# A change to a kernel

A Trainium2 kernel in raw Bass. Each change is traced through the code before it is run; then its result is given, and at the end why.

## The inputs

From the reference program:

~~~python
D_MODEL = 1024
BATCH = 1
SEQ = 512
DEPTH = 1
DEC_BATCH = 8
DEC_SEQ = 1
PAST_LEN = 4096
PAGE_SIZE = 128
D_RNN = D_MODEL
RG_BLOCKS = 16
RG_BW = D_RNN // RG_BLOCKS
CONV_W = 4
RG_C = 8.0
GLA_HEADS = 4
GLA_DK = D_MODEL // 2
GLA_DV = D_MODEL
GLA_DKH = GLA_DK // GLA_HEADS
GLA_DVH = GLA_DV // GLA_HEADS
GLA_RANK = 16
GLA_TAU = 16.0
GLA_CHUNK = 64
N_GROUPS = 4
EXP_PER_GROUP = 8
N_EXPERTS = N_GROUPS * EXP_PER_GROUP
D_EXPERT = 512
TOP_K = 2
MOE_BLOCK = 128
ALPHA = (2.0 * DEPTH) ** 0.25
BETA = (8.0 * DEPTH) ** -0.25
LN_EPS = 1e-5
RMS_EPS = 1e-6
N_IN = 2 * D_RNN + 2 * GLA_DK + 2 * GLA_DV + GLA_RANK + 2 * D_MODEL
kernel_name = 'hawk_gla_hiermoe_deepnorm_adaln_step'
F32 = jnp.float32
~~~

The reference program's inputs, by name, type and shape:

~~~text
x_prompt: float32 [1, 512, 1024]
x_sample: float32 [8, 1, 1024]
state_conv: float32 [1, 8, 3, 1024]
state_rglru: float32 [1, 8, 1024]
state_gla: float32 [1, 8, 4, 128, 256]
c_prompt: float32 [1, 1024]
c_sample: float32 [8, 1024]
w_mod: float32 [1, 1024, 6144]
b_mod: float32 [1, 6144]
w_in: float32 [1, 1024, 7184]
b_in: float32 [1, 7184]
conv_w: float32 [1, 4, 1024]
conv_b: float32 [1, 1024]
rg_wa: float32 [1, 16, 64, 64]
rg_ba: float32 [1, 1024]
rg_wx: float32 [1, 16, 64, 64]
rg_bx: float32 [1, 1024]
rg_lambda: float32 [1, 1024]
gla_wa2: float32 [1, 16, 512]
gla_ba: float32 [1, 512]
gla_norm_g: float32 [1, 256]
p_a: float32 [1, 1024, 1024]
p_b: float32 [1, 1024, 1024]
w_o: float32 [1, 1024, 1024]
ln1_g: float32 [1, 1024]
ln1_b: float32 [1, 1024]
w_grp: float32 [1, 1024, 4]
b_grp: float32 [1, 4]
w_exp: float32 [1, 1024, 32]
b_exp: float32 [1, 32]
we_gate: float32 [1, 32, 1024, 512]
we_up: float32 [1, 32, 1024, 512]
we_down: float32 [1, 32, 512, 1024]
ln2_g: float32 [1, 1024]
ln2_b: float32 [1, 1024]
~~~

## The kernel

This version passes the check below. Parts that the changes do not touch are left out, as marked.

~~~python
from contextlib import ExitStack
import concourse.bass as bass
from concourse import mybir
F32 = mybir.dt.float32
I32 = mybir.dt.int32
ACT = mybir.ActivationFunctionType
ALU = mybir.AluOpType
AX = mybir.AxisListType.X
P = 128
D = 1024
KD = D // P
T = 512
NS = 8
NT = T + NS
HALF = NT // 2
TILES = 5
CONV = 4
HEADS = 4
DKH = 128
DVH = 256
CH = 64
NCH = T // CH
RANK = 16
TAU = 16.0
NG = 4
EPG = 8
NE = NG * EPG
DE = 512
CAP = 64
PAIRS = 2 * NT
NBLK = 48
TW = NBLK + 2
SPLITS = 9
OOB = 1 << 20
ALPHA = 2.0 ** 0.25
LN_EPS = 1e-5
RMS_EPS = 1e-6
BIG = 1e30
WT = KD * 512
R_C = 0
R_CONVST = 9
R_H0 = 33
R_CONVW = 41
R_CONVB = 45
R_BA = 46
R_BX = 47
R_LAM = 48
R_BIN = 49
R_MISC = 56
ROWS = 57
# ... lines 51 to 78 left out
JOBS = plan_jobs()
INDEX = {job: n for n, job in enumerate(JOBS)}
WTILES = ([("w_mod", m * 512) for m in range(12)]
# ... lines 82 to 85 left out
MOD_TILES = 12
def ring_slot(t):
    return t % 3 if t < MOD_TILES else t % 2
def ring_plan():
    last, turns, plan = {}, {}, []
    for t in range(len(WTILES)):
        s = ring_slot(t)
        turns[s] = turns.get(s, 0) + 1
        plan.append((s, last.get(s), turns[s]))
        last[s] = t
    return plan
RING = ring_plan()
def build(nc, t, outs):
    (y_prompt, y_sample, new_conv_p, new_rg_p, new_gla_p, new_conv_s, new_rg_s, new_gla_s) = outs
    hf_dram = nc.dram_tensor("hf_scratch", (NT, D), F32, kind="Internal").ap()
    table_dram = nc.dram_tensor("table_scratch", (CAP * TW, 2), I32, kind="Internal").ap()
    pair_dram = nc.dram_tensor("pair_scratch", (PAIRS, D), F32, kind="Internal").ap()
    with ExitStack() as ctx:
        sem_names = {}
        def sem(name):
            sem_names[name] = ctx.enter_context(nc.semaphore(name))
            return sem_names[name]
        MEM = 53100
        mem = ctx.enter_context(nc.sbuf_tensor("mem", [P, MEM], F32))
        ps = ctx.enter_context(nc.psum_tensor("ps", [P, 8, 512], F32))
        def area(at, *shape):
            n = 1
            for s in shape:
                n *= s
            v = mem[:, at:at + n]
            if len(shape) == 2:
                v = v.rearrange("p (a b) -> p a b", b=shape[1])
            if len(shape) == 3:
                v = v.rearrange("p (a b c) -> p a b c", b=shape[1], c=shape[2])
            return v
        ring = [area(s * WT, KD, 512) for s in range(6)]
        B = 3 * WT
        hT = area(B, KD, NT)
        O = area(B + 4160, KD, NT)
        TB = B + 8320
# ... lines 126 to 132 left out
        A = area(A0, KD, NT)
        Q = area(A0 + 4160, KD, NT)
        Z0 = A0 + 8320
        Z = area(Z0, KD, NT)
        L = area(Z0, HEADS, NT)
        K2 = area(Z0 + 2080, HEADS, NT)
        EX = area(TB, HEADS, NT)
# ... lines 140 to 144 left out
        S = [area(Z0, HEADS, DVH), area(Z0 + 1040, HEADS, DVH)]
# ... lines 146 to 156 left out
        xT = [area(Z0 + 512 * j, KD, CAP) for j in range(2)]
        sg = [area(Z0 + 1024 + 512 * j, DE) for j in range(2)]
        act = [area(Z0 + 2048 + 512 * j, DE) for j in range(2)]
        acT = [area(Z0 + 3072 + 256 * j, 4, CAP) for j in range(2)]
# ... lines 161 to 165 left out
        small = [Z0 + 4160]
        def keep(*shape):
            n = 1
            for s in shape:
                n *= s
            v = area(small[0], *shape)
            small[0] += n
            assert small[0] <= MEM, small[0]
            return v
        ident = keep(P)
        ones = keep(P)
# ... lines 177 to 180 left out
        cs = keep(KD, 9)
        modT = keep(16, 9)
        alpha_w = keep(KD, RANK)
        route_w = keep(KD, NG + NE)
        route_b = keep(NG + NE)
        lam = keep(6, 8)
        rl = keep(KD, 11)
        hl = keep(KD, 9)
        tmp8 = keep(4, 8)
        qs = keep(HEADS, NS)
        ela = keep(HEADS, NS)
        dec = keep(HEADS, NCH)
        bt = keep(HEADS, NCH)
        stats = keep(2, 6)
        mv = keep(4)
        wpair = keep(TILES, 2)
        wa2 = area(2 * WT + 2048, 512)
        al = area(2 * WT + 2560, NT)
        scan_mask = area(2 * WT + 3080, NT)
        v_samp = area(2 * WT, D)
        v_samp = keep(D)
        rt = [TB]
        def rtmp(*shape):
            n = 1
            for s in shape:
                n *= s
            v = area(rt[0], *shape)
            rt[0] += n
            assert rt[0] <= TB + 3968
            return v
        LG = rtmp(TILES, NG + NE)
        j4 = rtmp(NG)
        j32 = rtmp(NE)
        m64 = rtmp(SPLITS)
        g_eq = rtmp(TILES, NG)
        g_e = rtmp(TILES, NG)
        g_m = rtmp(12, TILES)
        ml = rtmp(TILES, NE)
        e_eq = rtmp(TILES, NE)
        OH = rtmp(TILES, 2, NE)
        M = rtmp(TILES, NE)
        rank = rtmp(TILES, NE)
        cnt = rtmp(4, NE)
        many = rtmp(NE, SPLITS)
        prod = rtmp(TILES, 2, NE)
        r1 = rtmp(TILES, 2)
        b1 = rtmp(TILES, 2)
        q1 = rtmp(TILES, 2)
        ge = rtmp(TILES * 2, SPLITS - 1)
        blk_f = rtmp(NBLK)
        iota_i = rtmp(64)
        addr_f = rtmp(TILES, 2)
        addr_i = keep(TILES, 2).bitcast(I32)
        payload = keep(TILES, 2, 2).bitcast(I32)
        blk_i = keep(NBLK + 1).bitcast(I32)
        idx = area(Z0 + 3584, TW, 2).bitcast(I32)
        gidx = [area(Z0 + 3700 + j, 1).bitcast(I32) for j in range(2)]
        sidx = [area(Z0 + 3702 + j, 1).bitcast(I32) for j in range(2)]
        oobt = area(2 * WT, TW * 2).bitcast(I32)
        outrow = area(2 * WT + 1024, 2, D)
        job_done = sem("job_done")
        slot_free = [sem(f"slot_free{s}") for s in range(3)]
# ... lines 243 to 254 left out
        dve_step = sem("dve_step")
# ... lines 256 to 310 left out
        m_ready = sem("m_ready")
        iotas = sem("iotas")
        addr_ready = sem("addr_ready")
        table_clear = sem("table_clear")
        oob_ready = sem("oob_ready")
        table_filled = sem("table_filled")
        blocks_ready = sem("blocks_ready")
        pair = lambda name: [sem(f"{name}{j}") for j in range(2)]
        we_in = [sem(f"we_in{s}") for s in range(6)]
        xg_clear = sem("xg_clear")
        idx_copied = sem("idx_copied")
        xg_in = pair("xg_in")
        moved = pair("moved")
        xt_done = pair("xt_done")
        xT_ready = pair("xT_ready")
        gu_done = pair("gu_done")
        sg_ready = pair("sg_ready")
        act_ready = pair("act_ready")
        tr_done = pair("tr_done")
        acT_ready = pair("acT_ready")
        dn_done = pair("dn_done")
        y_ready = pair("y_ready")
        started = sem("started")
        scattered = sem("scattered")
        pe_turns = sem("pe_turns")
        pool_turns = sem("pool_turns")
        ln2_in = sem("ln2_in")
        yp_in = [sem(f"yp_in{i}") for i in range(TILES)]
        yw_ready = sem("yw_ready")
        fin_q = sem("fin_q")
        fin_a = sem("fin_a")
        norm_ready = sem("norm_ready")
        y_out_ready = sem("y_out_ready")
        out_sem = sem("out_sem")
        STARTS_AT_ONE = [s for l in (xt_done, xT_ready, gu_done, act_ready, tr_done, acT_ready, dn_done, y_ready)
                         for s in l]
        def rows(i):
            return P if i < 4 else NS
        def slot_banks(job):
            s = 2 * (INDEX[job] % 3)
            return ps[:, s:s + 2, :]
        def two_halves(job):
            return slot_banks(job)[:, :, 0:HALF]
        def halves(v):
            return v.rearrange("p (h n) -> p h n", h=2)
        def await_job(eng, job):
            eng.wait_ge(job_done, INDEX[job] + 1)
        def freed(job):
            return slot_free[INDEX[job] % 3]
        block = ctx.enter_context(nc.Block())
        @block.sync
        def _(sp):
            sp.dma_start(x_tok[0:NS, 4, :], t["x_sample"].rearrange("b o d -> (b o) d")).then_inc(x_in, 16)
            sp.dma_start(x_tok[:, 0:4, :], t["x_prompt"][0].rearrange("(i p) d -> p i d", p=P)).then_inc(x_in, 16)
            def load_tile(n):
                name, col = WTILES[n]
                s, before, _ = RING[n]
                if before is not None:
                    sp.wait_ge(w_used, before + 1)
                sp.dma_start(ring[s], t[name][0][:, col:col + 512].rearrange("(k p) n -> p k n", p=P))\
                  .then_inc(w_in_slot[s], 16)
            for n in range(MOD_TILES + 8):
                load_tile(n)
            def load_state(b):
                if b >= 2:
                    sp.wait_ge(st_out[b % 2], 16 * (b // 2))
                    sp.wait_ge(job_done, INDEX[("os", b - 2)] + 1)
                else:
                    sp.wait_ge(job_done, INDEX[("kt", 3)] + 1)
                    sp.wait_ge(kt_ready, 1)
                sp.dma_start(st[b % 2], t["state_gla"][0, b].rearrange("h k v -> k h v")).then_inc(st_in[b % 2], 16)
# ... lines 382 to 396 left out
            sp.wait_ge(outs_ready, 2)
            sp.dma_start(new_rg_p[0], outrow[0:1, 1, :]).then_inc(out_sem, 16)
            sp.dma_start(new_rg_s[0], outrow[1:9, 1, :]).then_inc(out_sem, 16)
            for i in range(TILES):
                sp.wait_ge(hf_ready, i + 1)
                sp.dma_start(hf_dram[i * P:i * P + rows(i), :], hf[i % 2][0:rows(i), :]).then_inc(hf_out[i % 2], 16)
            sp.wait_ge(blocks_ready, 1)
            sp.wait_ge(started, 1)
            n = sp.value_load(blk_i[0:1, NBLK:NBLK + 1], min_val=0, max_val=NBLK)
            sp.wait_ge(out_sem, 16 * 4)
            with sp.Fori(0, NBLK // 2) as i:
                for j in range(2):
                    with sp.If(n > i * 2 + j):
                        e = sp.value_load(blk_i[0:1, bass.ds(i * 2 + j, 1)], min_val=0, max_val=NE - 1)
                        sp.wait_ge(gu_done[j], i + 1)
                        for s, w in ((0, "we_gate"), (1, "we_up")):
                            sp.dma_start(ring[3 * j + s], t[w][0, bass.ds(e, 1)].rearrange("o (p k) n -> p (o k) n", p=P))\
                              .then_inc(we_in[3 * j + s], 16)
                        sp.wait_ge(dn_done[j], i + 1)
                        if j == 1:
                            sp.wait_ge(addr_ready, 1)
                        sp.dma_start(ring[3 * j + 2].rearrange("p k n -> p (k n)"),
                                     t["we_down"][0, bass.ds(e, 1)].rearrange("o (p k) n -> p (o k n)", p=P))\
                          .then_inc(we_in[3 * j + 2], 16)
            sp.wait_ge(scattered, 1)
            for i in range(TILES):
                r = rows(i)
                sp.dma_start(yp[i][0:r], pair_dram[2 * P * i:2 * P * i + 2 * r, :].rearrange("(p k) d -> p k d", k=2))\
                  .then_inc(yp_in[i], 16)
            for v, name in enumerate(("ln2_g", "ln2_b")):
                sp.dma_start(ln2[:, v, :], t[name][0:1, :].to_broadcast([P, D])).then_inc(ln2_in, 16)
            for i in range(TILES):
                sp.wait_ge(y_out_ready, i + 1)
                r = rows(i)
                dst = y_prompt[0][i * P:i * P + r, :] if i < 4 else y_sample.rearrange("b o d -> (b o) d")
                sp.dma_start(dst, ft[i][0:r, :]).then_inc(out_sem, 16)
            sp.wait_ge(out_sem, 16 * (4 + TILES))
# ... lines 434 to 437 left out
        def _(pool):
            steps = [0]
            def link(ins):
                steps[0] += 1
                ins.then_inc(pool_step, 1)
                pool.wait_ge(pool_step, steps[0])
            link(pool.memset(packrows[0:ROWS, :], 0.0))
            pool.sem_inc(rows_clear, 1)
            link(pool.memset(ident[:], 0.0))
            link(pool.memset(ones[:], 1.0))
            link(pool.memset(maskT[:], 1.0))
            link(pool.affine_select(out=ident[:], in_=ident[:], compare_op=ALU.not_equal, fill=1.0, base=0,
                               pattern=[[-1, P]], channel_multiplier=1))
            link(pool.affine_select(out=upper[:], in_=ones[:], compare_op=ALU.is_ge, fill=0.0, base=-1,
                               pattern=[[1, P]], channel_multiplier=-1))
            link(pool.affine_select(out=sel8[0:9, :], in_=ones[0:9, :], compare_op=ALU.is_ge, fill=0.0, base=-8,
                               pattern=[[0, P]], channel_multiplier=1))
            for q in range(2):
# ... lines 456 to 471 left out
            pool.wait_ge(o_done, NCH)
            pool.iota(oobt[0:CAP, :], pattern=[[0, TW * 2]], base=OOB, channel_multiplier=0).then_inc(oob_ready, 1)
            pool.wait_ge(oob_ready, 1)
            pool.dma_start(table_dram.rearrange("(p b) c -> p (b c)", p=CAP), oobt[0:CAP, :]).then_inc(table_clear, 16)
            pool.wait_ge(yb_ready, KD)
            ii = iota_i.bitcast(I32)
            link(pool.iota(ii[:, 0:NG], pattern=[[1, NG]], base=-99, channel_multiplier=0))
            link(pool.tensor_copy(j4[:], ii[:, 0:NG]))
            link(pool.iota(ii[:, 0:NE], pattern=[[1, NE]], base=-99, channel_multiplier=0))
            link(pool.tensor_copy(j32[:], ii[:, 0:NE]))
            link(pool.iota(ii[:, 0:SPLITS], pattern=[[CAP, SPLITS]], base=0, channel_multiplier=0))
            link(pool.tensor_copy(m64[:], ii[:, 0:SPLITS]))
            link(pool.iota(ii[:, 0:NBLK], pattern=[[1, NBLK]], base=0, channel_multiplier=0))
            link(pool.tensor_copy(blk_f[:], ii[:, 0:NBLK]))
            for k in range(2):
                link(pool.iota(payload[:, :, k, 0], pattern=[[P, TILES]], base=0, channel_multiplier=1))
                link(pool.iota(payload[:, :, k, 1], pattern=[[2 * P, TILES]], base=k, channel_multiplier=2))
            link(pool.memset(LG[:, 4, :], 0.0))
            pool.sem_inc(iotas, 1)
            for s in STARTS_AT_ONE:
                pool.sem_inc(s, 1)
            pool.sem_inc(started, 1)
            pool.wait_ge(addr_ready, 1)
            pool.wait_ge(table_clear, 16)
            for i in range(TILES):
                for k in range(2):
                    pool.indirect_dma_start(
                        table_dram, bass.IndirectOffsetOnAxis(ap=addr_i[0:rows(i), i, k:k + 1], axis=0),
                        payload[0:rows(i), i, k, :], None).then_inc(table_filled, 16)
            for j in range(2):
                link(pool.memset(xg[j][0:CAP, :], 0.0))
            pool.wait_ge(table_filled, 16 * 2 * TILES)
            tv = table_dram.rearrange("(p b) c -> p b c", p=CAP)
            for j in range(2):
                h = TW // 2
                pool.dma_start(idx[0:CAP, j * h:j * h + h, :], tv[:, j * h:j * h + h, :]).then_inc(moved[j], 16)
            pool.wait_ge(moved[0], 16)
            pool.wait_ge(moved[1], 16)
            for j in range(2):
                pool.wait_ge(hf_out[j], 16 * (3 - j))
            def gather(j):
                pool.sem_inc(pool_turns, 1)
                pool.indirect_dma_start(xg[j][0:CAP, :], None, hf_dram,
                                        bass.IndirectOffsetOnAxis(ap=gidx[j][0:CAP, 0:1], axis=0),
                                        bounds_check=NT - 1, oob_is_err=False).then_inc(xg_in[j], 16)
            for j in range(2):
                pool.tensor_copy(gidx[j][0:CAP, :], idx[0:CAP, j, 0:1]).then_inc(idx_copied, 1)
                pool.wait_ge(idx_copied, j + 1)
                gather(j)
            pool.wait_ge(blocks_ready, 1)
            n = pool.value_load(blk_i[0:1, NBLK:NBLK + 1], min_val=0, max_val=NBLK)
            with pool.Fori(0, NBLK // 2) as i:
                for j in range(2):
                    with pool.If(n > i * 2 + j):
                        pool.wait_ge(xt_done[j], i + 2)
                        pool.tensor_copy(gidx[j][0:CAP, :], idx[0:CAP, bass.ds(i * 2 + (j + 2), 1), 0:1]
                                         .rearrange("p o c -> p (o c)")).then_inc(idx_copied, 1)
                        pool.wait_ge(idx_copied, i * 4 + (2 * j + 3))
                        gather(j)
                        pool.wait_ge(moved[j], i * 16 + 16)
                        pool.tensor_copy(sidx[j][0:CAP, :], idx[0:CAP, bass.ds(i * 2 + j, 1), 1:2]
                                         .rearrange("p o c -> p (o c)")).then_inc(idx_copied, 1)
                        pool.wait_ge(idx_copied, i * 4 + (2 * j + 4))
                        pool.wait_ge(y_ready[j], i * 2 + 3)
                        pool.sem_inc(pool_turns, 1)
                        pool.indirect_dma_start(
                            pair_dram, bass.IndirectOffsetOnAxis(ap=sidx[j][0:CAP, 0:1], axis=0),
                            yb[j][0:CAP, :], None, bounds_check=PAIRS - 1, oob_is_err=False).then_inc(moved[j], 16)
            with pool.Fori(0, NBLK // 2) as i:
                for j in range(2):
                    with pool.If(n > i * 2 + j):
                        pool.wait_ge(moved[j], i * 16 + 32)
                        pool.sem_inc(pool_turns, 1)
            pool.sem_inc(scattered, 1)
        @block.scalar
        def _(sc):
            steps = [0]
            def link(ins):
                steps[0] += 1
                ins.then_inc(act_step, 1)
                sc.wait_ge(act_step, steps[0])
# ... lines 553 to 562 left out
            for c0, m, src in ((0, 512, t["gla_ba"]), (512, 256, t["gla_norm_g"]), (768, RANK, b_in[:, 5120:5136])):
                sc.dma_start(packrows[R_MISC:R_MISC + 1, c0:c0 + m], src).then_inc(pack_in, 16)
            sc.dma_start(mod_sb[0:9, :], t["b_mod"][0:1, :].to_broadcast([9, 6 * D])).then_inc(bmod_in, 16)
            sc.dma_start(alpha_w[:], t["w_in"][0][:, 5120:5136].rearrange("(k p) n -> p k n", p=P)).then_inc(small_in, 16)
            sc.dma_start(route_w[:, :, 0:NG], t["w_grp"][0].rearrange("(k p) n -> p k n", p=P)).then_inc(small_in, 16)
            sc.dma_start(route_w[:, :, NG:NG + NE], t["w_exp"][0].rearrange("(k p) n -> p k n", p=P)).then_inc(small_in, 16)
            sc.dma_start(route_b[:, 0:NG], t["b_grp"][0:1, :].to_broadcast([P, NG])).then_inc(small_in, 16)
            sc.dma_start(route_b[:, NG:NG + NE], t["b_exp"][0:1, :].to_broadcast([P, NE])).then_inc(small_in, 16)
            sc.dma_start(new_conv_s[0, :, 0:2, :], t["state_conv"][0][:, 1:3, :]).then_inc(s_out, 16)
            await_job(sc, ("pack", 0))
# ... lines 573 to 594 left out
            def evacuate(job, out, func, bias, ready, half_view=True):
                await_job(sc, job)
                src = two_halves(job)
                sc.activation(halves(out), src, func, bias=bias).then_inc(freed(job), 1)
                return ready
            def sqrt_step(c):
                sc.wait_ge(th_ready, c + 1)
                sc.activation(rg["sq"][c % 2], rg["th"][c % 2], ACT.Sqrt).then_inc(sqrt_ready, 1)
# ... lines 603 to 674 left out
            def square(h):
                if h >= 2:
                    await_job(sc, ("ss", h - 2))
                sc.activation(sq[h % 2], O[:, 2 * h:2 * h + 2, :], ACT.Square).then_inc(sq_ready, 1)
            def root(h):
                sc.wait_ge(var_ready, h + 1)
                sc.activation(rms[h % 2], rms[h % 2], ACT.Sqrt).then_inc(rms_ready, 1)
            def gate(c):
                await_job(sc, ("gg", c))
                if c >= 2:
                    sc.wait_ge(yb_ready, c - 1)
                link(sc.activation(halves(gt[c % 2]), two_halves(("gg", c)), ACT.Silu,
                                   bias=fp[:, c, R_BIN + 4:R_BIN + 5]))
                sc.sem_inc(freed(("gg", c)), 1)
                sc.sem_inc(gt_ready, 1)
# ... lines 690 to 723 left out
            for v, name in enumerate(("ln1_g", "ln1_b")):
                sc.dma_start(lnp[:, v, :], t[name][0:1, :].to_broadcast([P, D])).then_inc(lnp_in, 16)
            for i in range(TILES):
                for k in range(2):
# ... lines 728 to 738 left out
            sc.wait_ge(ge_q, 2)
            sc.activation(g_m[:, 6, :], g_m[:, 5, :], ACT.Exp).then_inc(ge_a, 1)
            sc.wait_ge(blocks_ready, 1)
            sc.wait_ge(started, 1)
            sc.wait_ge(xt_done[0], 2)
            sc.activation(xT[0], ps[:, 0, :].rearrange("p (k n) -> p k n", k=KD), ACT.Copy).then_inc(xT_ready[0], 1)
            n = sc.value_load(blk_i[0:1, NBLK:NBLK + 1], min_val=0, max_val=NBLK)
            with sc.Fori(0, NBLK // 2) as i:
                for j in range(2):
                    with sc.If(n > i * 2 + j):
                        sc.wait_ge(gu_done[j], i + 2)
                        sc.wait_ge(act_ready[j], i + 1)
                        sc.activation(sg[j][CAP:2 * CAP, :], ps[0:CAP, 2 + j, :], ACT.Silu).then_inc(sg_ready[j], 1)
                        sc.wait_ge(xt_done[1 - j], i + (2 + j))
                        sc.wait_ge(gu_done[1 - j], i + (1 + j))
                        sc.activation(xT[1 - j], ps[:, 1 - j, :].rearrange("p (k n) -> p k n", k=KD), ACT.Copy)\
                          .then_inc(xT_ready[1 - j], 1)
                        sc.wait_ge(tr_done[j], i + 2)
                        sc.wait_ge(dn_done[j], i + 1)
                        sc.activation(acT[j], ps[:, 6 + j, 0:4 * CAP].rearrange("p (k n) -> p k n", k=4), ACT.Copy)\
                          .then_inc(acT_ready[j], 1)
                        sc.wait_ge(dn_done[j], i + 2)
                        sc.wait_ge(moved[j], i * 16 + 16)
                        sc.activation(yb[j][0:CAP, 512:1024], ps[CAP:2 * CAP, 4 + j, :], ACT.Copy).then_inc(y_ready[j], 1)
            for i in range(TILES):
                r = rows(i)
                sc.wait_ge(yp_in[i], 16)
                sc.activation(yp[i][0:r, 0, :], yp[i][0:r, 0, :], ACT.Copy, scale=wpair[0:r, i, 0:1]).then_inc(yw_ready, 1)
# ... lines 767 to 771 left out
        def _(v):
            steps = [0]
            def link(ins):
                steps[0] += 1
                ins.then_inc(dve_step, 1)
                v.wait_ge(dve_step, steps[0])
            roots = [0]
            def layer_stats(x, r, ask, answer):
                link(v.bn_stats(stats[0:r, 0, :], x[:, 0:512]))
                link(v.bn_stats(stats[0:r, 1, :], x[:, 512:1024]))
                link(v.bn_aggr(mv[0:r, 0:2], stats[0:r].rearrange("p a b -> p (a b)")))
                v.tensor_scalar_add(mv[0:r, 1:2], mv[0:r, 1:2], LN_EPS).then_inc(ask, 1)
                roots[0] += 1
                v.wait_ge(answer, roots[0])
                link(v.reciprocal(mv[0:r, 3:4], mv[0:r, 2:3]))
            def normalise(out, x, r):
                return v.tensor_scalar(out, x, mv[0:r, 0:1], mv[0:r, 3:4], ALU.subtract, ALU.mult)
# ... lines 789 to 804 left out
            def add_mod(m):
                await_job(v, ("mod", m))
                cols = mod_sb[0:9, m * 512:(m + 1) * 512]
                link(v.tensor_tensor(cols, cols, slot_banks(("mod", m))[0:9, 0, :], ALU.add))
                v.sem_inc(freed(("mod", m)), 1)
# ... lines 810 to 895 left out
            for n in range(NCH):
# ... lines 897 to 904 left out
                v.sem_inc(attm_ready, 1)
                await_job(v, ("ds", n))
                if n >= 1:
                    v.wait_ge(o_done, n)
# ... lines 909 to 916 left out
                v.sem_inc(freed(("ds", n)), 1)
# ... lines 918 to 928 left out
            def variance(h):
                await_job(v, ("ss", h))
                link(v.tensor_scalar(halves(rms[h % 2]), two_halves(("ss", h)), 1.0 / DVH, RMS_EPS, ALU.mult, ALU.add))
                v.sem_inc(freed(("ss", h)), 1)
                v.sem_inc(var_ready, 1)
            def rescale(h):
                v.wait_ge(rms_ready, h + 1)
                link(v.reciprocal(rms[h % 2][:], rms[h % 2][:]))
                for d in range(2):
                    link(v.scalar_tensor_tensor(O[:, 2 * h + d, :], O[:, 2 * h + d, :], fp[:, 4 + d, R_MISC:R_MISC + 1],
                                                rms[h % 2][:], ALU.mult, ALU.mult))
            def gate(c):
                v.wait_ge(gt_ready, c + 1)
                link(v.tensor_tensor(O[:, c, :], O[:, c, :], gt[c % 2][:], ALU.mult))
                v.sem_inc(yb_ready, 1)
# ... lines 944 to 974 left out
            def modvec(k, i):
                return bc[:, k, :] if i < 4 else mod_sb[0:NS, (2 + k) * D:(3 + k) * D]
            def add_route_bias(i):
                r = rows(i)
                await_job(v, ("lg", i))
                if i == 4:
                    v.wait_ge(iotas, 1)
                link(v.tensor_tensor(LG[0:r, i, :], slot_banks(("lg", i))[0:r, 0, 0:NG + NE], route_b[0:r, :], ALU.add))
                v.sem_inc(freed(("lg", i)), 1)
# ... lines 984 to 1010 left out
            GL = LG[:, :, 0:NG]
            EL = LG[:, :, NG:NG + NE].rearrange("p t (g e) -> p t g e", g=NG)
# ... lines 1013 to 1015 left out
            def first_of(eq, jb, low, oh, n):
                link(v.tensor_tensor(eq, eq, jb, ALU.mult))
                link(v.tensor_reduce(low, eq, AX, ALU.min))
                link(v.tensor_tensor(oh, jb, bro(low, n), ALU.is_equal))
            link(v.tensor_reduce(g_m[:, 0, :], GL, AX, ALU.max))
            link(v.tensor_tensor(g_e[:], GL, bro(g_m[:, 0, :], NG), ALU.subtract))
            v.sem_inc(ge_q, 1)
            link(v.tensor_tensor(g_eq[:], GL, bro(g_m[:, 0, :], NG), ALU.is_equal))
            link(v.tensor_tensor(g_eq[:], g_eq[:], j4b, ALU.mult))
            link(v.tensor_reduce(g_m[:, 1, :], g_eq[:], AX, ALU.min))
            link(v.tensor_tensor(g_eq[:], j4b, bro(g_m[:, 1, :], NG), ALU.is_equal))
            v.wait_ge(ge_a, 1)
            link(v.tensor_reduce(g_m[:, 2, :], g_e[:], AX, ALU.add))
            link(v.reciprocal(g_m[:, 2, :], g_m[:, 2, :]))
            mlg = ml.rearrange("p t (g e) -> p t g e", g=NG)
            for i in range(TILES):
                gb = g_eq[:, i, :].unsqueeze(2).to_broadcast([P, NG, EPG])
                link(v.tensor_tensor(mlg[:, i], EL[:, i], gb, ALU.mult))
                link(v.tensor_scalar(e_eq[:, i, :].rearrange("p (g e) -> p g e", g=NG), gb, -1.0, BIG, ALU.add, ALU.mult))
            link(v.tensor_tensor(ml[:], ml[:], e_eq[:], ALU.add))
            for k in range(2):
                link(v.tensor_reduce(g_m[:, 3 + k, :], ml[:], AX, ALU.max))
                link(v.tensor_tensor(e_eq[:], ml[:], bro(g_m[:, 3 + k, :], NE), ALU.is_equal))
                first_of(e_eq[:], j32b, g_m[:, 7, :], OH[:, :, k, :], NE)
# ... lines 1040 to 1052 left out
            link(v.tensor_copy(rank[:], rk[:, 0:TILES, :]))
            cb = rk[:, TILES, :].unsqueeze(2).to_broadcast([P, NE, SPLITS])
            link(v.tensor_tensor(many[:], cb, m64.unsqueeze(1).to_broadcast([P, NE, SPLITS]), ALU.is_gt))
            link(v.tensor_reduce(cnt[:, 0, :], many[:], AX, ALU.add))
            link(v.tensor_tensor_scan(cnt[:, 1, :], ones[:, 0:NE], cnt[:, 0, :], 0.0, ALU.mult, ALU.add))
            link(v.tensor_tensor(cnt[:, 2, :], cnt[:, 1, :], cnt[:, 0, :], ALU.subtract))
            big = area(B, NBLK, NE)
            link(v.tensor_tensor(big[0:1], cnt[0:1, 1, :].unsqueeze(1).to_broadcast([1, NBLK, NE]),
                                 blk_f[0:1, :].unsqueeze(2).to_broadcast([1, NBLK, NE]), ALU.is_le))
            link(v.tensor_reduce(blk_f[0:1, :], big[0:1], AX, ALU.add))
            link(v.tensor_scalar_min(blk_f[0:1, :], blk_f[0:1, :], float(NE - 1)))
            link(v.tensor_copy(blk_i[0:1, 0:NBLK], blk_f[0:1, :]))
            link(v.tensor_copy(blk_i[0:1, NBLK:NBLK + 1], cnt[0:1, 1, NE - 1:NE]))
            v.sem_inc(blocks_ready, 1)
            for k in range(2):
                link(v.tensor_tensor(prod[:, :, k, :], OH[:, :, k, :], rank[:], ALU.mult))
            link(v.tensor_reduce(r1[:], prod[:], AX, ALU.add))
            for k in range(2):
                link(v.tensor_tensor(prod[:, :, k, :], OH[:, :, k, :],
                                     cnt[:, 2, :].unsqueeze(1).to_broadcast([P, TILES, NE]), ALU.mult))
            link(v.tensor_reduce(b1[:], prod[:], AX, ALU.add))
            r1f = r1.rearrange("p t k -> p (t k)")
            link(v.tensor_tensor(ge[:], r1f.unsqueeze(2).to_broadcast([P, 2 * TILES, SPLITS - 1]),
                                 m64[:, 1:SPLITS].unsqueeze(1).to_broadcast([P, 2 * TILES, SPLITS - 1]), ALU.is_ge))
            link(v.tensor_reduce(q1.rearrange("p t k -> p (t k)"), ge[:], AX, ALU.add))
            link(v.scalar_tensor_tensor(addr_f[:], r1[:], float(TW), b1[:], ALU.mult, ALU.add))
            link(v.scalar_tensor_tensor(addr_f[:], q1[:], float(1 - CAP * TW), addr_f[:], ALU.mult, ALU.add))
            link(v.tensor_copy(addr_i[:], addr_f[:]))
            v.sem_inc(addr_ready, 1)
            n = v.value_load(blk_i[0:1, NBLK:NBLK + 1], min_val=0, max_val=NBLK)
            with v.Fori(0, NBLK // 2) as i:
                for j in range(2):
                    with v.If(n > i * 2 + j):
                        v.wait_ge(sg_ready[j], i + 1)
                        v.wait_ge(tr_done[j], i + 1)
                        v.tensor_tensor(act[j][0:CAP, :], sg[j][CAP:2 * CAP, :], ps[CAP:2 * CAP, 2 + j, :], ALU.mult)\
                         .then_inc(act_ready[j], 1)
                        v.wait_ge(dn_done[j], i + 2)
                        v.wait_ge(moved[j], i * 16 + 16)
                        v.tensor_copy(yb[j][0:CAP, 0:512], ps[0:CAP, 4 + j, :]).then_inc(y_ready[j], 1)
            v.wait_ge(ln2_in, 32)
            roots[0] = 0
            for i in range(TILES):
                r = rows(i)
# ... lines 1097 to 1108 left out
        def _(pe):
            def start(job):
                n = INDEX[job]
                if n >= 3:
                    pe.wait_ge(slot_free[n % 3], n // 3)
                return slot_banks(job)
            def done(ins):
                ins.then_inc(job_done, 1)
            tiles = [0]
            def weight_tile():
                s, _, turn = RING[tiles[0]]
                tiles[0] += 1
                pe.wait_ge(w_in_slot[s], 16 * turn)
                return ring[s]
            def tile_used():
                pe.sem_inc(w_used, 1)
            def project(job, w, col, m, src, k_blocks=KD):
                out = start(job)
                for h in range(2):
                    for k in range(k_blocks):
                        ins = pe.matmul(out[0:m, h, 0:HALF], w[:, k, col:col + m],
                                        src[:, k, h * HALF:(h + 1) * HALF], start=(k == 0), stop=(k == k_blocks - 1))
                done(ins)
# ... lines 1132 to 1161 left out
            def last_of_tile(job):
                pe.wait_ge(job_done, INDEX[job] + 1)
                tile_used()
# ... lines 1165 to 1197 left out
            def v_transpose(c):
                pe.wait_ge(vf_ready, c + 1)
                out = start(("vt", c))
                for i in range(4):
                    pe.transpose(out[:, 0, i * P:(i + 1) * P], vf[c % 2][:, i * P:(i + 1) * P], ident[:])
                done(pe.transpose(out[0:NS, 1, 0:P], vf[c % 2][:, T:NT], ident[:]))
# ... lines 1204 to 1258 left out
            def squares(h):
                pe.wait_ge(sq_ready, h + 1)
                out = start(("ss", h))
                for half in range(2):
                    for d in range(2):
                        ins = pe.matmul(out[:, half, 0:HALF], ones[:], sq[h % 2][:, d, half * HALF:(half + 1) * HALF],
                                        start=(d == 0), stop=(d == 1))
                done(ins)
# ... lines 1267 to 1327 left out
            for i in range(TILES + 1):
                o = out[:, 0, i * NE:(i + 1) * NE]
                for k in range(min(i, TILES)):
                    r = rows(k)
                    pe.matmul(o, ones[0:r, :], M[0:r, k, :], start=(k == 0), stop=(i == TILES and k == TILES - 1))
                if i < TILES:
                    r = rows(i)
                    pe.matmul(o, upper[0:r, :], M[0:r, i, :], start=(i == 0), stop=True)
            done(pe.matmul(out[:, 0, 480:512], ones[:], M[:, 0, :], start=True, stop=True))
            def transpose_rows(j):
                pe.sem_inc(pe_turns, 1)
                for k in range(KD):
                    ins = pe.transpose(ps[:, j, k * CAP:(k + 1) * CAP],
                                       xg[j][0:CAP, :].rearrange("s (p k) -> s k p", k=KD)[:, k, :], ident[0:CAP, 0:CAP])
                ins.then_inc(xt_done[j], 1)
            pe.wait_ge(started, 1)
            pe.wait_ge(blocks_ready, 1)
            pe.wait_ge(xg_in[0], 16)
            transpose_rows(0)
            n = pe.value_load(blk_i[0:1, NBLK:NBLK + 1], min_val=0, max_val=NBLK)
            with pe.Fori(0, NBLK // 2) as i:
                for j in range(2):
                    with pe.If(n > i * 2 + j):
                        pe.wait_ge(xT_ready[j], i + 2)
                        pe.wait_ge(act_ready[j], i + 1)
                        pe.wait_ge(we_in[3 * j], i * 16 + 16)
                        pe.wait_ge(we_in[3 * j + 1], i * 16 + 16)
                        for k in range(KD):
                            for q in range(2):
                                ins = pe.matmul(ps[CAP * q:CAP * q + CAP, 2 + j, :], xT[j][:, k, :], ring[3 * j + q][:, k, :],
                                                start=(k == 0), stop=(k == KD - 1))
                        ins.then_inc(gu_done[j], 1)
                        pe.wait_ge(xg_in[1 - j], i * 16 + 16 * (1 + j))
                        pe.wait_ge(xT_ready[1 - j], i + (1 + j))
                        transpose_rows(1 - j)
                        pe.wait_ge(act_ready[j], i + 2)
                        pe.wait_ge(acT_ready[j], i + 1)
                        pe.sem_inc(pe_turns, 1)
                        for k in range(4):
                            ins = pe.transpose(ps[:, 6 + j, k * CAP:(k + 1) * CAP],
                                               act[j][0:CAP, :].rearrange("s (p k) -> s k p", k=4)[:, k, :],
                                               ident[0:CAP, 0:CAP])
                        ins.then_inc(tr_done[j], 1)
                        pe.wait_ge(acT_ready[j], i + 2)
                        pe.wait_ge(y_ready[j], i * 2 + 1)
                        pe.wait_ge(we_in[3 * j + 2], i * 16 + 16)
                        wd = ring[3 * j + 2].rearrange("p k n -> p (k n)").rearrange("p (k n) -> p k n", k=4)
                        for k in range(4):
                            for q in range(2):
                                ins = pe.matmul(ps[CAP * q:CAP * q + CAP, 4 + j, :], acT[j][:, k, :],
                                                wd[:, k, q * 512:(q + 1) * 512], start=(k == 0), stop=(k == 3))
                        ins.then_inc(dn_done[j], 1)
_INS = ["x_prompt", "x_sample", "state_conv", "state_rglru", "state_gla", "c_prompt", "c_sample", "w_mod", "b_mod",
        "w_in", "b_in", "conv_w", "conv_b", "rg_wa", "rg_ba", "rg_wx", "rg_bx", "rg_lambda", "gla_wa2", "gla_ba",
        "gla_norm_g", "p_a", "p_b", "w_o", "ln1_g", "ln1_b", "w_grp", "b_grp", "w_exp", "b_exp", "we_gate", "we_up",
        "we_down", "ln2_g", "ln2_b"]
_OUTS = [(1, T, D), (NS, 1, D), (1, 1, CONV - 1, D), (1, 1, D), (1, 1, HEADS, DKH, DVH), (1, NS, CONV - 1, D),
         (1, NS, D), (1, NS, HEADS, DKH, DVH)]
def kernel(**inputs):
    import numpy as np
    import concourse.bacc as bacc
    from concourse.bass_utils import run_bass_kernel_spmd as run
    nc = bacc.Bacc("TRN2", target_bir_lowering=False, num_devices=1)
    arrays, t = {}, {}
    for name in _INS:
        a = np.ascontiguousarray(inputs[name])
        arrays[f"in_{name}"] = a
        t[name] = nc.dram_tensor(f"in_{name}", a.shape, mybir.dt.from_np(a.dtype), kind="ExternalInput").ap()
    outs = [nc.dram_tensor(f"out_{i}", s, F32, kind="ExternalOutput").ap() for i, s in enumerate(_OUTS)]
# ... lines 1397 to 1400 left out
~~~

## The check

Each version is built for the chip and then run in the instruction-level simulator with its race detector on. The run must end, and the outputs must be finite and agree with the reference within bounds. A version can fail by a data race, a semaphore race, a deadlock, NaN or inf, wrong values, a read of memory that it has not written, or a refusal by the build. The simulator fills memory that was never written with NaN and refuses most reads of bytes that still belong to an earlier tile. The race detector takes semaphore waits and drains, with what follows from them, as order. Queue order serves between TensorE's matmuls and transposes, except in the row-tile case below; on another engine it does not order a compute instruction's write after an earlier compute instruction's read, whatever the distance. It also counts as data races, when nothing orders them, two engines on one PSUM bank and 32-partition quadrant, reads included; two matmuls from different row tiles of one tiling mode into one bank and quadrant; and two Pool instructions in which different Q7 cores both read or both write the same 16 partitions, the cores being counted from each operand's start partition. A wait on an engine's compute instruction covers its earlier compute instructions. Most reads of SBUF or PSUM bytes last written under another tensor's name are refused, padding included.

## Change 1, to the kernel above

~~~diff
--- before.py
+++ after.py
@@ -220,7 +220,9 @@
         OH = rtmp(TILES, 2, NE)
         M = rtmp(TILES, NE)
         rank = rtmp(TILES, NE)
-        cnt = rtmp(4, NE)
+        cnt = rtmp(5, NE)
+        pl_f = rtmp(2 * NBLK)
+        pl_i = rtmp(2 * NBLK).bitcast(I32)
         many = rtmp(NE, SPLITS)
         prod = rtmp(TILES, 2, NE)
         r1 = rtmp(TILES, 2)
@@ -232,7 +234,10 @@
         addr_f = rtmp(TILES, 2)
         addr_i = keep(TILES, 2).bitcast(I32)
         payload = keep(TILES, 2, 2).bitcast(I32)
-        blk_i = keep(NBLK + 1).bitcast(I32)
+        plan = area(Z0 + 3720, 3 * NBLK + 2 * NE + 2).bitcast(I32)
+        BLK_SLOT, BLK_IN0, BLK_IN1 = 0, NBLK, 2 * NBLK
+        LD_EXPERT, LD_AFTER = 3 * NBLK, 3 * NBLK + NE
+        N_BLK, N_LD = 3 * NBLK + 2 * NE, 3 * NBLK + 2 * NE + 1
         idx = area(Z0 + 3584, TW, 2).bitcast(I32)
         gidx = [area(Z0 + 3700 + j, 1).bitcast(I32) for j in range(2)]
         sidx = [area(Z0 + 3702 + j, 1).bitcast(I32) for j in range(2)]
@@ -314,6 +319,7 @@
         table_clear = sem("table_clear")
         oob_ready = sem("oob_ready")
         table_filled = sem("table_filled")
+        loads_ready = sem("loads_ready")
         blocks_ready = sem("blocks_ready")
         pair = lambda name: [sem(f"{name}{j}") for j in range(2)]
         we_in = [sem(f"we_in{s}") for s in range(6)]
@@ -323,12 +329,12 @@
         moved = pair("moved")
         xt_done = pair("xt_done")
         xT_ready = pair("xT_ready")
-        gu_done = pair("gu_done")
+        gu_done = sem("gu_done")
         sg_ready = pair("sg_ready")
         act_ready = pair("act_ready")
         tr_done = pair("tr_done")
         acT_ready = pair("acT_ready")
-        dn_done = pair("dn_done")
+        dn_done = sem("dn_done")
         y_ready = pair("y_ready")
         started = sem("started")
         scattered = sem("scattered")
@@ -342,7 +348,7 @@
         norm_ready = sem("norm_ready")
         y_out_ready = sem("y_out_ready")
         out_sem = sem("out_sem")
-        STARTS_AT_ONE = [s for l in (xt_done, xT_ready, gu_done, act_ready, tr_done, acT_ready, dn_done, y_ready)
+        STARTS_AT_ONE = [s for l in (xt_done, xT_ready, act_ready, tr_done, acT_ready, y_ready)
                          for s in l]
         def rows(i):
             return P if i < 4 else NS
@@ -400,21 +406,24 @@
             for i in range(TILES):
                 sp.wait_ge(hf_ready, i + 1)
                 sp.dma_start(hf_dram[i * P:i * P + rows(i), :], hf[i % 2][0:rows(i), :]).then_inc(hf_out[i % 2], 16)
-            sp.wait_ge(blocks_ready, 1)
+            sp.wait_ge(loads_ready, 1)
             sp.wait_ge(started, 1)
-            n = sp.value_load(blk_i[0:1, NBLK:NBLK + 1], min_val=0, max_val=NBLK)
+            n = sp.value_load(plan[0:1, N_LD:N_LD + 1], min_val=0, max_val=NE)
             sp.wait_ge(out_sem, 16 * 4)
-            with sp.Fori(0, NBLK // 2) as i:
+            for m in range(3):
+                sp.sem_inc(we_in[3 + m], 16)
+            with sp.Fori(0, NE // 2) as i:
                 for j in range(2):
                     with sp.If(n > i * 2 + j):
-                        e = sp.value_load(blk_i[0:1, bass.ds(i * 2 + j, 1)], min_val=0, max_val=NE - 1)
-                        sp.wait_ge(gu_done[j], i + 1)
+                        e = sp.value_load(plan[0:1, bass.ds(i * 2 + (j + LD_EXPERT), 1)], min_val=0, max_val=NE - 1)
+                        after = sp.value_load(plan[0:1, bass.ds(i * 2 + (j + LD_AFTER), 1)], min_val=0, max_val=NBLK)
+                        sp.wait_ge(gu_done, after + 2)
                         for s, w in ((0, "we_gate"), (1, "we_up")):
                             sp.dma_start(ring[3 * j + s], t[w][0, bass.ds(e, 1)].rearrange("o (p k) n -> p (o k) n", p=P))\
                               .then_inc(we_in[3 * j + s], 16)
-                        sp.wait_ge(dn_done[j], i + 1)
+                        sp.wait_ge(dn_done, after + 2)
                         if j == 1:
-                            sp.wait_ge(addr_ready, 1)
+                            sp.wait_ge(blocks_ready, 1)
                         sp.dma_start(ring[3 * j + 2].rearrange("p k n -> p (k n)"),
                                      t["we_down"][0, bass.ds(e, 1)].rearrange("o (p k) n -> p (o k n)", p=P))\
                           .then_inc(we_in[3 * j + 2], 16)
@@ -490,6 +499,8 @@
             pool.sem_inc(iotas, 1)
             for s in STARTS_AT_ONE:
                 pool.sem_inc(s, 1)
+            pool.sem_inc(gu_done, 2)
+            pool.sem_inc(dn_done, 2)
             pool.sem_inc(started, 1)
             pool.wait_ge(addr_ready, 1)
             pool.wait_ge(table_clear, 16)
@@ -519,7 +530,7 @@
                 pool.wait_ge(idx_copied, j + 1)
                 gather(j)
             pool.wait_ge(blocks_ready, 1)
-            n = pool.value_load(blk_i[0:1, NBLK:NBLK + 1], min_val=0, max_val=NBLK)
+            n = pool.value_load(plan[0:1, N_BLK:N_BLK + 1], min_val=0, max_val=NBLK)
             with pool.Fori(0, NBLK // 2) as i:
                 for j in range(2):
                     with pool.If(n > i * 2 + j):
@@ -742,22 +753,22 @@
             sc.wait_ge(started, 1)
             sc.wait_ge(xt_done[0], 2)
             sc.activation(xT[0], ps[:, 0, :].rearrange("p (k n) -> p k n", k=KD), ACT.Copy).then_inc(xT_ready[0], 1)
-            n = sc.value_load(blk_i[0:1, NBLK:NBLK + 1], min_val=0, max_val=NBLK)
+            n = sc.value_load(plan[0:1, N_BLK:N_BLK + 1], min_val=0, max_val=NBLK)
             with sc.Fori(0, NBLK // 2) as i:
                 for j in range(2):
                     with sc.If(n > i * 2 + j):
-                        sc.wait_ge(gu_done[j], i + 2)
+                        sc.wait_ge(gu_done, i * 2 + (j + 3))
                         sc.wait_ge(act_ready[j], i + 1)
                         sc.activation(sg[j][CAP:2 * CAP, :], ps[0:CAP, 2 + j, :], ACT.Silu).then_inc(sg_ready[j], 1)
                         sc.wait_ge(xt_done[1 - j], i + (2 + j))
-                        sc.wait_ge(gu_done[1 - j], i + (1 + j))
+                        sc.wait_ge(gu_done, i * 2 + (j + 2))
                         sc.activation(xT[1 - j], ps[:, 1 - j, :].rearrange("p (k n) -> p k n", k=KD), ACT.Copy)\
                           .then_inc(xT_ready[1 - j], 1)
                         sc.wait_ge(tr_done[j], i + 2)
-                        sc.wait_ge(dn_done[j], i + 1)
+                        sc.wait_ge(dn_done, i * 2 + (j + 1))
                         sc.activation(acT[j], ps[:, 6 + j, 0:4 * CAP].rearrange("p (k n) -> p k n", k=4), ACT.Copy)\
                           .then_inc(acT_ready[j], 1)
-                        sc.wait_ge(dn_done[j], i + 2)
+                        sc.wait_ge(dn_done, i * 2 + (j + 3))
                         sc.wait_ge(moved[j], i * 16 + 16)
                         sc.activation(yb[j][0:CAP, 512:1024], ps[CAP:2 * CAP, 4 + j, :], ACT.Copy).then_inc(y_ready[j], 1)
             for i in range(TILES):
@@ -1056,14 +1067,24 @@
             link(v.tensor_reduce(cnt[:, 0, :], many[:], AX, ALU.add))
             link(v.tensor_tensor_scan(cnt[:, 1, :], ones[:, 0:NE], cnt[:, 0, :], 0.0, ALU.mult, ALU.add))
             link(v.tensor_tensor(cnt[:, 2, :], cnt[:, 1, :], cnt[:, 0, :], ALU.subtract))
-            big = area(B, NBLK, NE)
-            link(v.tensor_tensor(big[0:1], cnt[0:1, 1, :].unsqueeze(1).to_broadcast([1, NBLK, NE]),
-                                 blk_f[0:1, :].unsqueeze(2).to_broadcast([1, NBLK, NE]), ALU.is_le))
-            link(v.tensor_reduce(blk_f[0:1, :], big[0:1], AX, ALU.add))
-            link(v.tensor_scalar_min(blk_f[0:1, :], blk_f[0:1, :], float(NE - 1)))
-            link(v.tensor_copy(blk_i[0:1, 0:NBLK], blk_f[0:1, :]))
-            link(v.tensor_copy(blk_i[0:1, NBLK:NBLK + 1], cnt[0:1, 1, NE - 1:NE]))
-            v.sem_inc(blocks_ready, 1)
+            link(v.tensor_scalar_min(cnt[:, 3, :], cnt[:, 0, :], 1.0))
+            link(v.tensor_tensor_scan(cnt[:, 4, :], ones[:, 0:NE], cnt[:, 3, :], 0.0, ALU.mult, ALU.add))
+            big = area(Z0 + 1024, NBLK, NE)
+            def counted(limits, values, weights, n, out):
+                b = big[0:1, 0:n, :]
+                link(v.tensor_tensor(b, values.unsqueeze(1).to_broadcast([1, n, NE]),
+                                     limits.unsqueeze(2).to_broadcast([1, n, NE]), ALU.is_le))
+                if weights is not None:
+                    link(v.tensor_tensor(b, b, weights.unsqueeze(1).to_broadcast([1, n, NE]), ALU.mult))
+                link(v.tensor_reduce(out, b, AX, ALU.add))
+            counted(blk_f[0:1, 0:NE], cnt[0:1, 4, :], None, NE, pl_f[0:1, 0:NE])
+            link(v.tensor_scalar_min(plan[0:1, LD_EXPERT:LD_EXPERT + NE], pl_f[0:1, 0:NE], float(NE - 1)))
+            link(v.tensor_scalar_add(pl_f[0:1, NE:2 * NE], blk_f[0:1, 0:NE], -1.0))
+            counted(pl_f[0:1, NE:2 * NE], cnt[0:1, 4, :], cnt[0:1, 0, :], NE, pl_f[0:1, 0:NE])
+            link(v.tensor_copy(plan[0:1, LD_AFTER:LD_AFTER + NE], pl_f[0:1, 0:NE]))
+            link(v.tensor_copy(plan[0:1, N_BLK:N_BLK + 1], cnt[0:1, 1, NE - 1:NE]))
+            link(v.tensor_copy(plan[0:1, N_LD:N_LD + 1], cnt[0:1, 4, NE - 1:NE]))
+            v.sem_inc(loads_ready, 1)
             for k in range(2):
                 link(v.tensor_tensor(prod[:, :, k, :], OH[:, :, k, :], rank[:], ALU.mult))
             link(v.tensor_reduce(r1[:], prod[:], AX, ALU.add))
@@ -1079,7 +1100,16 @@
             link(v.scalar_tensor_tensor(addr_f[:], q1[:], float(1 - CAP * TW), addr_f[:], ALU.mult, ALU.add))
             link(v.tensor_copy(addr_i[:], addr_f[:]))
             v.sem_inc(addr_ready, 1)
-            n = v.value_load(blk_i[0:1, NBLK:NBLK + 1], min_val=0, max_val=NBLK)
+            counted(blk_f[0:1, :], cnt[0:1, 1, :], cnt[0:1, 3, :], NBLK, pl_f[0:1, 0:NBLK])
+            link(v.tensor_copy(pl_i[0:1, 0:NBLK], pl_f[0:1, 0:NBLK]))
+            one = lambda c, x, y, o1, o2: link(v.tensor_scalar(plan[0:1, c:c + NBLK], pl_i[0:1, 0:NBLK], x, y, o1, o2))
+            link(v.tensor_single_scalar(pl_i[0:1, NBLK:2 * NBLK], pl_i[0:1, 0:NBLK], 1, ALU.bitwise_and))
+            link(v.tensor_scalar_mul(plan[0:1, BLK_SLOT:BLK_SLOT + NBLK], pl_i[0:1, NBLK:2 * NBLK], 3 * WT))
+            for at, plus in ((BLK_IN0, 2), (BLK_IN1, 3)):
+                link(v.tensor_scalar_add(pl_i[0:1, NBLK:2 * NBLK], pl_i[0:1, 0:NBLK], plus))
+                link(v.tensor_single_scalar(plan[0:1, at:at + NBLK], pl_i[0:1, NBLK:2 * NBLK], 1, ALU.logical_shift_right))
+            v.sem_inc(blocks_ready, 1)
+            n = v.value_load(plan[0:1, N_BLK:N_BLK + 1], min_val=0, max_val=NBLK)
             with v.Fori(0, NBLK // 2) as i:
                 for j in range(2):
                     with v.If(n > i * 2 + j):
@@ -1087,7 +1117,7 @@
                         v.wait_ge(tr_done[j], i + 1)
                         v.tensor_tensor(act[j][0:CAP, :], sg[j][CAP:2 * CAP, :], ps[CAP:2 * CAP, 2 + j, :], ALU.mult)\
                          .then_inc(act_ready[j], 1)
-                        v.wait_ge(dn_done[j], i + 2)
+                        v.wait_ge(dn_done, i * 2 + (j + 3))
                         v.wait_ge(moved[j], i * 16 + 16)
                         v.tensor_copy(yb[j][0:CAP, 0:512], ps[0:CAP, 4 + j, :]).then_inc(y_ready[j], 1)
             v.wait_ge(ln2_in, 32)
@@ -1340,23 +1370,38 @@
                     ins = pe.transpose(ps[:, j, k * CAP:(k + 1) * CAP],
                                        xg[j][0:CAP, :].rearrange("s (p k) -> s k p", k=KD)[:, k, :], ident[0:CAP, 0:CAP])
                 ins.then_inc(xt_done[j], 1)
+            def gate_up(j, slot):
+                for k in range(KD):
+                    for q in range(2):
+                        ins = pe.matmul(ps[CAP * q:CAP * q + CAP, 2 + j, :], xT[j][:, k, :], ring[3 * slot + q][:, k, :],
+                                        start=(k == 0), stop=(k == KD - 1))
+                ins.then_inc(gu_done, 1)
+            def down(j, slot):
+                wd = ring[3 * slot + 2].rearrange("p k n -> p (k n)").rearrange("p (k n) -> p k n", k=4)
+                for k in range(4):
+                    for q in range(2):
+                        ins = pe.matmul(ps[CAP * q:CAP * q + CAP, 4 + j, :], acT[j][:, k, :],
+                                        wd[:, k, q * 512:(q + 1) * 512], start=(k == 0), stop=(k == 3))
+                ins.then_inc(dn_done, 1)
             pe.wait_ge(started, 1)
             pe.wait_ge(blocks_ready, 1)
             pe.wait_ge(xg_in[0], 16)
             transpose_rows(0)
-            n = pe.value_load(blk_i[0:1, NBLK:NBLK + 1], min_val=0, max_val=NBLK)
+            n = pe.value_load(plan[0:1, N_BLK:N_BLK + 1], min_val=0, max_val=NBLK)
             with pe.Fori(0, NBLK // 2) as i:
                 for j in range(2):
                     with pe.If(n > i * 2 + j):
                         pe.wait_ge(xT_ready[j], i + 2)
                         pe.wait_ge(act_ready[j], i + 1)
-                        pe.wait_ge(we_in[3 * j], i * 16 + 16)
-                        pe.wait_ge(we_in[3 * j + 1], i * 16 + 16)
-                        for k in range(KD):
-                            for q in range(2):
-                                ins = pe.matmul(ps[CAP * q:CAP * q + CAP, 2 + j, :], xT[j][:, k, :], ring[3 * j + q][:, k, :],
-                                                start=(k == 0), stop=(k == KD - 1))
-                        ins.then_inc(gu_done[j], 1)
+                        lies = pe.value_load(plan[0:1, bass.ds(i * 2 + j + BLK_SLOT, 1)], min_val=0, max_val=3 * WT)
+                        in0 = pe.value_load(plan[0:1, bass.ds(i * 2 + j + BLK_IN0, 1)], min_val=1, max_val=NE)
+                        in1 = pe.value_load(plan[0:1, bass.ds(i * 2 + j + BLK_IN1, 1)], min_val=1, max_val=NE)
+                        for m in range(2):
+                            pe.wait_ge(we_in[m], in0 * 16)
+                            pe.wait_ge(we_in[3 + m], in1 * 16)
+                        for slot in range(2):
+                            with pe.If(lies < 1 if slot == 0 else lies > 0):
+                                gate_up(j, slot)
                         pe.wait_ge(xg_in[1 - j], i * 16 + 16 * (1 + j))
                         pe.wait_ge(xT_ready[1 - j], i + (1 + j))
                         transpose_rows(1 - j)
@@ -1370,13 +1415,11 @@
                         ins.then_inc(tr_done[j], 1)
                         pe.wait_ge(acT_ready[j], i + 2)
                         pe.wait_ge(y_ready[j], i * 2 + 1)
-                        pe.wait_ge(we_in[3 * j + 2], i * 16 + 16)
-                        wd = ring[3 * j + 2].rearrange("p k n -> p (k n)").rearrange("p (k n) -> p k n", k=4)
-                        for k in range(4):
-                            for q in range(2):
-                                ins = pe.matmul(ps[CAP * q:CAP * q + CAP, 4 + j, :], acT[j][:, k, :],
-                                                wd[:, k, q * 512:(q + 1) * 512], start=(k == 0), stop=(k == 3))
-                        ins.then_inc(dn_done[j], 1)
+                        pe.wait_ge(we_in[2], in0 * 16)
+                        pe.wait_ge(we_in[5], in1 * 16)
+                        for slot in range(2):
+                            with pe.If(lies < 1 if slot == 0 else lies > 0):
+                                down(j, slot)
 _INS = ["x_prompt", "x_sample", "state_conv", "state_rglru", "state_gla", "c_prompt", "c_sample", "w_mod", "b_mod",
         "w_in", "b_in", "conv_w", "conv_b", "rg_wa", "rg_ba", "rg_wx", "rg_bx", "rg_lambda", "gla_wa2", "gla_ba",
         "gla_norm_g", "p_a", "p_b", "w_o", "ln1_g", "ln1_b", "w_grp", "b_grp", "w_exp", "b_exp", "we_gate", "we_up",
~~~

### Trace

1. The diff, in order.
 - `cnt` grows to 5 rows, and `pl_f` and `pl_i` are added to the `rtmp` area.
 - `blk_i` is replaced by `plan` at `Z0 + 3720`.
 - `loads_ready` is added. `gu_done` and `dn_done` become single semaphores that start at 2.
 - SP loops over non-empty experts and gives `we_in[3..5]` 16 at the start.
 - ScalarE and VectorE waits are renumbered.
 - VectorE builds the tables, with `big` moved to `Z0 + 1024`.
 - TensorE picks the ring slot by `If`.

2. Space. `plan` holds 3·48+64+2 = 210 words, `Z0+3720` to `Z0+3930`. `acT` ends at 3584, `idx` at 3684, `sidx` at 3704, and `keep` starts at 4160, so `plan` is clear of them. The `rtmp` rows sum to 2477 words, below 3968. The `keep` area shrinks by 49 words.

3. Load table. With block counts 2, 0, 1, 3 for the first experts, `cnt[:,3]` is 1,0,1,1 and `cnt[:,4]` is 1,1,2,3. Load 0 counts entries ≤ 0: none, expert 0. Load 1 counts entries ≤ 1: two, expert 2. Load 2 gives expert 3. These are right.
 `LD_AFTER` uses limits l−1 and weights `cnt[:,0]`: load 0 gives 0, load 1 gives 0, and load 2 gives 2+0 = 2, the blocks of load 0, whose slot it reuses. The minimum with 31 only touches unused tail entries.

4. Block table. The count with `cnt[:,1]` = 2,2,3,6 and weights `cnt[:,3]` gives ordinals 0,0,1,2,2,2 for blocks 0 to 5. `BLK_SLOT` becomes 0,0,12288,0,0,0. `BLK_IN0 = (L+2)>>1` gives 1,1,2 for L = 0,1,2, and `BLK_IN1 = (L+3)>>1` gives 1,2,2.
 Slot 0 has received 1,1,2 loads. Slot 1 has received 0,1,1, plus the initial 16, so 1,2,2. All agree, and every value is inside `min_val=1`. The largest, for L = 31, is 17, below `NE`.

5. `gu_done` and `dn_done`. Both begin at 2, and block b = 2i+j ends at b+3. ScalarE waits `i * 2 + (j + 3)` for its own block, and `i * 2 + (j + 2)` for block b−1 before overwriting `xT[1 - j]`. Its wait `dn_done` at `i*2+(j+1)` covers block b−2, the previous reader of `acT[j]`.
 Block 0 needs 2 and 1, both met by the start value. Block 5 needs 8, 7 and 6. A last block 47 (i = 23, j = 1) needs 50, 49 and 48. Nothing is weaker than the old pairs.

6. Can SP overwrite a slot still being read? Load 2 waits `gu_done` ≥ 4, which is blocks 0 and 1 finished, then `dn_done` ≥ 4 for the down tile. Load 1 goes in with no block done, into the other slot. The Trainium skill says matmuls complete in program order, so the increment on the last one covers the group. Overwriting is closed.

7. Is there a cycle? SP's load l needs only blocks of loads up to l−2, whose gate, up and down tiles were issued earlier in SP's order. TensorE's down step waits for `we_in[2]` and `we_in[5]` at counts reached by loads up to L. With a single non-empty expert, `in1` is 1 and the SP increment alone meets it. No cycle appears.

8. `sp.sem_inc(we_in[3 + m], 16)` on a DMA semaphore. The Trainium skill's DMA page advises a semaphore dedicated to DMA and zero at first DMA use, and warns that two DMAs in flight on one semaphore can meet a wait early. Can the wait for 32 be met early here? SP's increment precedes its DMA in program order, and the next DMA on that slot waits for every block of the earlier load, so only one DMA is open. 32 needs the increment plus the full 16. The wait for 16 protects no data of slot 1. The count closes, though it departs from the advice.

9. Pool's `sem_inc(gu_done, 2)` and `sem_inc(dn_done, 2)` stand before `started`. TensorE, which alone adds later, waits on `started`, and so do SP and ScalarE. VectorE's first `dn_done` wait follows `sg_ready` from ScalarE, hence also follows it. No mixed order arises.

10. Early loading. SP now begins after `loads_ready` while VectorE still uses `rtmp`. `ring[5]` is 20480 to 24576, and `TB` is 3·4096+8320 = 20608, so `rtmp` lies under `ring[5]`. `if j == 1: sp.wait_ge(blocks_ready, 1)` precedes that load, and `blocks_ready` follows VectorE's last linked use of `cnt`, `blk_f`, `pl_f` and `pl_i`. `ring[3]` would have struck the old `big` at `B`; the new `big` is in the Z0 area. Both close.

11. New `big` covers `Z0+1024` to `Z0+2560` on partition 0, over `sg` and part of `act`. ScalarE writes `sg` only after `blocks_ready`, and `act` is VectorE's own later write. Pool's work between `addr_ready` and `blocks_ready` touches `addr_i`, `payload`, `idx`, `gidx` and `xg`; all but `xg` lie at 3584 or above. `xg` and `hf` are placed on unprinted lines, so an older tenant of this range cannot be ruled out and is not guessed at.

12. `plan` fields. SP reads words 144 to 207 and 209 after `loads_ready`, while VectorE then writes words 0 to 143: disjoint. TensorE, Pool and ScalarE read after `blocks_ready`; VectorE's `N_BLK` read follows its own linked write. Every word read was written: LD fields over 32, BLK fields over 48, and both counts.

13. Operand legality. The bit operations read and write int32 `pl_i` or `plan`, and the Trainium skill says bit-vector mode keeps AND and logical shifts exact on the 32-bit lane. The multiply by 12288 stays far below 2^24. Each step is linked, so the read-after-write hazard on VectorE is covered. The lambda `one` is never called.

14. TensorE branches. `lies < 1` and `lies > 0` are exclusive, so one `gate_up` and one `down` run per block, each adding one. PSUM banks 2+j and 4+j keep their `act_ready` and `y_ready` waits. Partitions 0 to 63 and 64 to 127 still separate the VectorE and ScalarE readers of bank 4+j.

15. Weighing. No printed line yields a certain fault. The riskiest new access is the early write into ring 3 to 5 under the routing scratch, closed for `ring[5]` by `sp.wait_ge(blocks_ready, 1)` and for `ring[3]` by moving `big`. The residue is the unseen tenants of the Z0 area (a data race) and the preset DMA semaphore. The forecast is a pass.

Verdict before the run: it passes the check (chance of passing: 73 in 100).

### Result

The version passed the check.

## Why change 1 passed

A near version failed with a data race:

~~~text
RaceCondition: Single-core race (core 0)
WRITE(mem) without proper synchronization with prior op WRITE(mem) which is DVE instruction #537, but this WRITE is only synchronized with DVE instructions through #525. The current op is SDMA packets on HWDGE queue of SP (qSPDynamicHW) engines 0,1,2,3,4,5,6,7,8,9,10,11,12,13,14,15 (#63 on engine 0).
Prior Instruction I-2731 : DVE TensorTensor out=[dt.float32@mem_set+12288:[[53100, 1], [1, 1536]]] in=[dt.float32@mem_set+21925:[[53100, 1], [0, 48], [1, 32]], dt.float32@mem_set+22963:[[53100, 1], [1, 48], [0, 32]]] op=AluOpType.is_le  update:S[dve_step]++1
[cut]
~~~

From that version to this one:

~~~diff
--- before.py
+++ after.py
@@ -1070,5 +1070,5 @@
             link(v.tensor_scalar_min(cnt[:, 3, :], cnt[:, 0, :], 1.0))
             link(v.tensor_tensor_scan(cnt[:, 4, :], ones[:, 0:NE], cnt[:, 3, :], 0.0, ALU.mult, ALU.add))
-            big = area(B, NBLK, NE)
+            big = area(Z0 + 1024, NBLK, NE)
             def counted(limits, values, weights, n, out):
                 b = big[0:1, 0:n, :]
~~~

SP now starts loading after `sp.wait_ge(loads_ready, 1)`. VectorE still has the block table to build, and its last `counted(...)` writes `big` after that point. `ring[3]` starts at word 3·4096 = 12288, which is also `B`. The first load with j = 1 waits, for `ring[3]`, on `gu_done` at its start value 2, so that tile may land while VectorE is still counting. `big = area(Z0 + 1024, NBLK, NE)` keeps the scratch out of the ring. The `rtmp` words under `ring[5]` are held by `sp.wait_ge(blocks_ready, 1)`.

The near version keeps `big = area(B, NBLK, NE)`. Its message names a VectorE `is_le` writing 1536 words from 12288, with shapes 48 by 32. That is the `NBLK` call, reading `cnt` row 1 at 21925 and `blk_f` at 22963. The later write is an SP DMA ordered with VectorE only through #525, while the writer is #537. Its destination is cut; likely it is `ring[3]`, and #525 likely lies at or before `loads_ready`.

The rule comes from the check: without a wait, two engines' accesses to one memory are unordered. In the old kernel `big` was finished before `blocks_ready`, which SP awaited.

The trace in hindsight. The forecast was right. Step 10 decided it: it placed `rtmp` under `ring[5]`, found the `blocks_ready` wait, and saw that `ring[3]` would have struck the old `big`. The near run confirms that clash. Recounted: `rtmp` 2477 words, `plan` ending at `Z0+3930`, ordinals 0,0,1,2,2,2, waits 50, 49 and 48 for block 47.

Step 11 left the older tenants of the new `big` range open; the pass settles that for the checker only. Step 8's doubt about presetting a DMA semaphore with 16 is likewise settled for the checker; the chip is not run.

To carry over. When a change lets DMA loads start on an earlier semaphore, list every scratch area that overlaps the destinations and is still written or read after that semaphore, and find for each the wait or the move that separates them.
